# A change to a kernel

A Trainium2 kernel in Tile. Each change is traced through the code before it is run; then its result is given, and at the end why.

## The inputs

From the reference program:

~~~python
D_MODEL = 1024
BATCH = 1
SEQ = 512
DEPTH = 2
CHUNK = 64
N_META = 16
N_A_LAYERS = DEPTH // 2
N_B_LAYERS = DEPTH - N_A_LAYERS
D_RNN = 3 * D_MODEL // 2
N_LRU_BLOCKS = 16
LRU_BLOCK = D_RNN // N_LRU_BLOCKS
LRU_C = 8.0
CONV_A_WIDTH = 4
N_FOX_HEADS = 16
FOX_HEAD_DIM = D_MODEL // N_FOX_HEADS
Q_BLOCK = 128
D_FF = ((8 * D_MODEL // 3 + 255) // 256) * 256
CONV_F_WIDTH = 3
DN_ALPHA = (2 * DEPTH) ** 0.25
DN_BETA = (8 * DEPTH) ** -0.25
LN_EPS = 1e-5
kernel_name = "yoco_rglru_fox_convffn_deepnorm"
_drawn_inputs = setup_inputs
def setup_inputs(seed: int = 0) -> dict:
    key = jax.random.key(seed)
    ks = jax.random.split(key, 24)
    f32 = jnp.float32
    d = D_MODEL
    def nrm(k, shape, scale):
        return jax.random.normal(k, shape, f32) * scale
    u = jax.random.uniform(ks[9], (N_A_LAYERS, D_RNN), f32, 0.9, 0.999)
    a0 = u ** (1.0 / LRU_C)
    lam = jnp.log(a0) - jnp.log1p(-a0)
    kv_w = jnp.concatenate([
        nrm(ks[11], (d, d), d ** -0.5),
        nrm(ks[12], (d, d), d ** -0.5 * DN_BETA),
        nrm(ks[13], (d, N_FOX_HEADS), d ** -0.5),
    ], axis=1)
    return {
        "x": nrm(ks[0], (BATCH, SEQ, d), 1.0),
        "meta": nrm(ks[1], (N_META, d), 1.0),
        "a_w_in": nrm(ks[2], (N_A_LAYERS, d, 2 * D_RNN), d ** -0.5),
        "a_conv_w": nrm(ks[3], (N_A_LAYERS, CONV_A_WIDTH, D_RNN), CONV_A_WIDTH ** -0.5),
        "a_conv_b": nrm(ks[4], (N_A_LAYERS, D_RNN), 0.02),
        "a_w_r": nrm(ks[5], (N_A_LAYERS, N_LRU_BLOCKS, LRU_BLOCK, LRU_BLOCK), LRU_BLOCK ** -0.5),
        "a_b_r": nrm(ks[6], (N_A_LAYERS, D_RNN), 0.02),
        "a_w_i": nrm(ks[7], (N_A_LAYERS, N_LRU_BLOCKS, LRU_BLOCK, LRU_BLOCK), LRU_BLOCK ** -0.5),
        "a_b_i": nrm(ks[8], (N_A_LAYERS, D_RNN), 0.02),
        "a_lambda": lam,
        "a_w_out": nrm(ks[10], (N_A_LAYERS, D_RNN, d), D_RNN ** -0.5 * DN_BETA),
        "kv_w": kv_w,
        "kv_f_b": jax.random.uniform(ks[14], (N_FOX_HEADS,), f32, 1.0, 4.0),
        "b_w_in": nrm(ks[15], (N_B_LAYERS, d, 2 * d), d ** -0.5),
        "b_w_out": nrm(ks[16], (N_B_LAYERS, d, d), d ** -0.5 * DN_BETA),
        "f_w_in": nrm(ks[17], (DEPTH, d, 2 * D_FF), d ** -0.5),
        "f_conv_w": nrm(ks[18], (DEPTH, CONV_F_WIDTH, 2 * D_FF), CONV_F_WIDTH ** -0.5),
        "f_conv_b": nrm(ks[19], (DEPTH, 2 * D_FF), 0.02),
        "f_w_out": nrm(ks[20], (DEPTH, D_FF, d), D_FF ** -0.5 * DN_BETA),
        "ln1_g": 1.0 + nrm(ks[21], (DEPTH, d), 0.02),
        "ln1_b": nrm(ks[22], (DEPTH, d), 0.02),
        "ln2_g": 1.0 + nrm(ks[23], (DEPTH, d), 0.02),
        "ln2_b": nrm(jax.random.fold_in(key, 99), (DEPTH, d), 0.02),
    }
def setup_inputs(seed=0):
    import zlib
    import numpy as np
    out = dict(_drawn_inputs(seed))
    spreads = {}
    factors = {'a_b_r': 64.0,
     'a_b_i': 58.895,
     'kv_f_b': 166.704,
     'f_conv_b': 6.282,
     'kv_w': 3.006,
     'b_w_in': 4.486,
     'b_w_out': 3.584}
    for name, (base, spread) in spreads.items():
        noise = np.random.default_rng([zlib.crc32(name.encode()), seed]).standard_normal(out[name].shape)
        drawn = base * np.exp(spread * noise) if base else spread * noise
        out[name] = __import__('jax').numpy.asarray(drawn.astype(out[name].dtype))
    for name, factor in factors.items():
        out[name] = (out[name] * factor).astype(out[name].dtype)
    return out
~~~

## The kernel

This version passes the check below. Parts that the changes do not touch are left out, as marked.

~~~python
import math
from contextlib import ExitStack
import concourse.bass as bass
import concourse.tile as tile
from concourse import mybir
from concourse._compat import with_exitstack
F32 = mybir.dt.float32
F32R = mybir.dt.float32r
AF = mybir.ActivationFunctionType
ALU = mybir.AluOpType
AX = mybir.AxisListType
D, SEQ, META = 1024, 512, 16
T = SEQ + META
RNN, FF, HEADS, HD = 1536, 2816, 16, 64
KD, KR, KF = D // 128, RNN // 128, FF // 128
ALPHA = 4.0 ** 0.25
EPS = 1e-5
PAD = 4
SLOT = PAD + T
NG, NL = 45, 3
AHEAD, EARLY, URGENT = 50, 200, 200
BEFORE = "g0 g0 g1 g1"
SUMMED = "p1 p1"
STARTED = "v1 p1 p1"
PLAN = [
    "- v1 v1 v1", "v1 p2 p2 p2", "g2 p2 g2 -", "p3 p3 p3 p3", "- g3 g3 p4", "p4 g4 p4 p4", "v2 v2 v2 v2", "v2 g4 p5 p5",
    "p5 p5 g5 g5", "p6 p6 p6 p6", "v3 v3 v3 v3+p7", "v3 g6 p7 p7", "p7 - g6 g7", "g7 e e e", "e e e e", "- e e e"]
LRU_W = 960
LRU_AT = {"00": 0, "11": 128, "22": 256, "2": 384, "1": 416, "mid": 544, "12": 672, "10": 704, "mid lo": 832}
ORDER = "S0 G0 R3 R4 G1 R5 L0 S1 R6 G2 R7 L1 G3 R8 S2 G4 R9 E0 E1 E2 L2 F0 G5 F1 R10 F2 R11 S3 G6 L3 " \
    "E3 E4 E5 G7 F3 G8 F4 F5 G9 E6 E7 E8 F6 F7 F8 G10 E9 F9 G11 E10 F10 E11 F11"
P_ACW, P_ACB, P_BR, P_BI, P_LAM = 0, 48, 60, 72, 84
P_FC = 96
P_LN = P_FC + 2 * 4 * 44
NPRM = P_LN + 2 * 4 * 8
class Slot:
    def __init__(self, ap):
        self.f, self.r = ap.bitcast(F32), ap.bitcast(F32R)
class Memory:
    def __init__(self, pool, n, name):
        self.pool, self.idle, self.count, self.name = pool, list(range(n)), 0, name
    def take(self, dtype):
        p = Place()
        p.owner, p.i = self, self.idle.pop(0)
        self.count += 1
        p.ap = self.pool.tile([128, 2 * SLOT], dtype, tag=f"{self.name}{p.i}", bufs=1, name=f"{self.name}_{self.count}")
        p.slots = [Slot(p.ap[:, :SLOT]), Slot(p.ap[:, SLOT:])]
        return p
class Place:
    def __getitem__(self, j):
        return self.slots[j]
    def free(self):
        self.owner.idle.append(self.i)
@with_exitstack
def trunk(ctx: ExitStack, tc: tile.TileContext, d, out):
    nc = tc.nc
    const = ctx.enter_context(tc.tile_pool(name="const", bufs=1))
    psum = ctx.enter_context(tc.tile_pool(name="psum", bufs=1, space=bass.MemoryType.PSUM))
    mem, loads = Memory(const, NG, "g"), Memory(const, NL, "l")
    turn, reserved = [0], set()
    def fresh_bank(i):
        return psum.tile([128, 512], F32, tag=f"b{i}", bufs=1, name="bank")
    def bank():
        while turn[0] % 8 in reserved:
            turn[0] += 1
        turn[0] += 1
        return fresh_bank((turn[0] - 1) % 8)
    prm = const.tile([128, NPRM], F32, name="prm")
    cst = const.tile([128, 272], F32, name="cst")
    small = const.tile([128, 176], F32, name="small")
    shifts = const.tile([128, 2 * KD], F32, name="shifts")
    ones = const.tile([128, 128], F32, name="ones")
    fb = const.tile([128, HEADS], F32, name="fb")
    ident, tri = cst[:, 0:128], cst[:, 128:256]
    eps = small[:, 36:37]
    def col(i):
        return prm[:, i:i + 1]
    line, late = [None], [None]
    def kept(x, engine):
        if line[0]:
            tc.stamp_issue_order_token(x.ins, line[0] + engine)
        return x
    def tt(eng, o, a, b, op):
        return kept(eng.tensor_tensor(o, a, b, op=op), "v" if eng is nc.vector else "p")
    def stt(o, a, s, b, op0, op1):
        return kept(nc.vector.scalar_tensor_tensor(o, in0=a, scalar=s, in1=b, op0=op0, op1=op1), "v")
    def act(o, i, f, order=None, **k):
        x = nc.scalar.activation(o, i, f, **k)
        if order:
            tc.stamp_issue_order_token(x.ins, order)
            return x
        return kept(x, "a")
    def in_line(f):
        def run(*a, **k):
            line[0] = "norm"
            x = f(*a, **k)
            line[0] = None
            return x
        return run
    class Weights:
        def __init__(self, ap, per=8, width=128, pool=None, pool_step=1, soon=AHEAD):
            self.ap, self.per, self.width, self.pool, self.pool_step, self.soon = ap, per, width, pool, pool_step, soon
            self.live = {}
        def lows(self, n):
            by_pool = self.pool is not None and n >= self.pool and (n - self.pool) % self.pool_step == 0
            return nc.gpsimd if by_pool else nc.vector
        def get(self, i, engine=None):
            n = i // self.per
            if n not in self.live:
                w = self.per * self.width
                raw, hi, lo = loads.take(F32), mem.take(F32R), mem.take(F32R)
                with tc.high_priority(EARLY):
                    nc.sync.dma_start(raw.ap[:, :w], self.ap[n])
                with tc.high_priority(self.soon):
                    line[0] = late[0]
                    kept(nc.scalar.copy(hi.ap[:, :w], raw.ap[:, :w]), "a")
                    tt(engine or self.lows(n), lo.ap[:, :w], raw.ap[:, :w], hi.ap[:, :w].bitcast(F32), ALU.subtract)
                    line[0] = None
                raw.free()
                self.live[n] = hi, lo
            hi, lo = self.live[n]
            s = slice((i % self.per) * self.width, (i % self.per + 1) * self.width)
            return hi.ap[:, s], lo.ap[:, s]
        def ahead(self, n):
            for i in range(n):
                self.get(i * self.per)
        def drop(self, upto):
            for n in sorted(self.live):
                if (n + 1) * self.per <= upto:
                    for p in self.live.pop(n):
                        p.free()
    def mm(ps, w, x, first, last):
        nc.tensor.matmul(ps, lhsT=w, rhs=x, start=first, stop=last)
    def turned(ps, x):
        nc.tensor.transpose(ps, x, ident[:x.shape[0], :x.shape[0]])
    def project(ps, W, base, xs, cols, n=None, k0=0, between={}):
        n = n or len(xs)
        for k, x in enumerate(xs, k0):
            if k in between:
                between[k]()
            wh, wl = W.get(base + k)
            xh, xl = x[0].r[:, cols], x[1].r[:, cols]
            mm(ps, wh, xh, k == 0, False)
            mm(ps, wh, xl, False, False)
            mm(ps, wl, xh, False, k == n - 1)
    def keep_warm(bank, n):
        for _ in range(n):
            nc.tensor.matmul(bank[:, 384:512], lhsT=ones, rhs=ones, start=True, stop=True)
    def project_all(units, xs, between={}, warm=None):
        n = len(xs)
        for k, x in enumerate(xs):
            if k in between:
                between[k]()
            if warm and k == 0:
                keep_warm(*warm)
            for ps, W, base, cols in units:
                project(ps, W, base, [x], cols, n, k)
    def split(p, src, cols, rows=slice(0, 128), func=AF.Copy, **k):
        act(p[0].r[rows, cols], src, AF.Copy)
        tt(nc.vector, p[1].r[rows, cols], src, p[0].f[rows, cols], ALU.subtract)
    def split_half(p, src, cols):
        act(p[0].r[:, cols], src, AF.Copy, scale=0.5)
        stt(p[1].r[:, cols], src, 0.5, p[0].f[:, cols], ALU.mult, ALU.subtract)
    def tok(a, n):
        return slice(PAD + a, PAD + a + n)
    A = slice(PAD, SLOT)
# ... lines 167 to 179 left out
    def log1p_series(o, e, t1, t2):
        nc.vector.tensor_scalar(t1, e, 2.0, None, op0=ALU.add)
        nc.vector.reciprocal(t2, t1)
        tt(nc.vector, t1, e, t2, ALU.mult)
        tt(nc.vector, t2, t1, t1, ALU.mult)
        nc.vector.tensor_scalar(o, t2, 1.0 / 15.0, None, op0=ALU.mult)
        for n in (13, 11, 9, 7, 5, 3):
            stt(o, o, 1.0 / n, t2, ALU.add, ALU.mult)
        stt(o, o, 1.0, t1, ALU.add, ALU.mult)
        nc.vector.tensor_scalar(o, o, 2.0, None, op0=ALU.mult)
    m8, p4 = small[:, 0:12], small[:, 12:24]
    def decay_rates():
        lam = prm[:, P_LAM:P_LAM + KR]
        w0, w1, w2, w3 = (small[:, 40 + 12 * i:52 + 12 * i] for i in range(4))
        act(w0, lam, AF.Abs)
        act(w0, w0, AF.Exp, scale=-1.0)
        log1p_series(w3, w0, w1, w2)
        nc.vector.tensor_scalar(w1, lam, -1.0, 0.0, op0=ALU.mult, op1=ALU.max)
        tt(nc.vector, w1, w1, w3, ALU.add)
        nc.vector.tensor_scalar(m8, w1, -8.0, None, op0=ALU.mult)
        nc.vector.tensor_scalar(p4, w1, 4.0, None, op0=ALU.mult)
        nc.sync.dma_start(cst, d["cst"])
        nc.sync.dma_start(fb, d["fb"])
# ... lines 203 to 214 left out
    def norm_shifts():
        for i in range(2):
            b = prm[:, P_LN + 32 * i + 8:P_LN + 32 * i + 16]
            nc.vector.tensor_scalar(shifts[:, KD * i:KD * i + KD], b, ALPHA, None, op0=ALU.mult)
    class Norm:
        open = rest = shifted = None
        short = False
        def __init__(self, old, old32, halves, layer, which, tail, keep=True):
            self.old, self.old32, self.halves, self.tail, self.keep = old, old32, halves, tail, keep
            self.base = P_LN + (layer * 4 + which * 2) * 8
            self.rp, self.banks, self.script = None, {}, "fff|fm|f|f|f|fsss|fsss|fsssssssss".split("|")
        def r(self, m, c):
            return self.rp[m // 2][m % 2].f[:, c]
# ... lines 228 to 254 left out
        def begin_all(self, m):
            if self.rp is None:
                self.rp = [mem.take(F32) for _ in range(KD // 2)]
            for t0, n in self.halves:
                c = tok(t0, n)
                r = self.r(m, c)
                hi, lo = self.old[m].slots
                nc.gpsimd.tensor_tensor(r, hi.f[:, c], lo.f[:, c], op=ALU.add)
                nc.gpsimd.tensor_scalar(r, r, ALPHA, 0.0, op0=ALU.mult, op1=ALU.add)
        def take(self, r, m, ps):
            if self.shifted is None:
                tt(nc.vector, r, r, ps, ALU.add)
            else:
                i = KD * self.shifted + m
                stt(r, r, shifts[:, i:i + 1], ps, ALU.add, ALU.add)
        def sum(self, m, h, ps):
            t0, n = self.halves[h]
            self.take(self.r(m, tok(t0, n)), m, ps[:, :n])
        def late(self, m, h, c, ps):
            r, S = self.r(m, c), self.S[0].f[:, c]
            self.take(r, m, ps)
            tt(nc.vector, S, S, r, ALU.add)
            self.square(m, h, c)
        def center(self, h, first):
            for _ in self.centred(h, first):
                pass
        def centred(self, h, first=False):
            whole = self.short and h == 1
            t0, n = self.halves[h]
# ... lines 284 to 287 left out
            def begin():
                mean = bank()[:, :n]
                mm(mean, ones, S, True, True)
                act(s, mean, AF.Copy, scale=KD / early)
                stt(S, s, -float(early), S, ALU.mult, ALU.add)
# ... lines 293 to 312 left out
            in_line(act)(small[:, 38:39], self.X[1].f[:, c.start:c.start + 1], AF.Sqrt)
        def square(self, m, h, c, whole=False):
            r, q = self.r(m, c), self.Q[0].f[:, c]
            e = nc.vector if m >= KD - self.tail and not whole else nc.gpsimd
            if m == 0:
                act(q, r, AF.Square)
            else:
                x = (self.X[0], self.X[1], self.Q[1])[m % 3].f[:, c]
                act(x, r, AF.Square)
                tt(e, q, q, x, ALU.add)
        def places(self, h):
            n = self.halves[h][1]
            blocks = -(-n // 128)
            w = -(-n // blocks // 32) * 32
            return w, [min(i * w, n - w) for i in range(blocks)]
        def its_bank(self, i, h):
            if h == 0 and i not in self.banks:
                b = bank()
                self.banks[i] = (turn[0] - 1) % 8
                return b
            return fresh_bank(self.banks[i])
        @in_line
        def measure(self, h):
            t0 = self.halves[h][0]
            w, at = self.places(h)
            B = len(at)
# ... lines 339 to 350 left out
        def spread(self, h, new):
            chunk = in_line(self.chunk)
            yield in_line(self.begin)(h)
            for m in range(KD):
                yield chunk(h, m, new)
            yield in_line(self.lows)()
# ... lines 357 to 375 left out
        def chunk(self, h, m, new):
            t0, n = self.halves[h]
            c = tok(t0, n)
            r = self.r(m, c)
            g, b = col(self.base + m), col(self.base + 8 + m)
            stt(r, r, g, self.rstd[:, :n] if m < 2 else self.Q[0].f[:, c], ALU.mult, ALU.mult)
            p = new[m]
            act(p[0].r[:, c], r, AF.Identity, bias=b)
            self.lows()
            self.open = p[1].r[:, c], r, b, p[0].f[:, c], ALU.add, ALU.subtract
        def lows(self):
            if self.open:
                stt(*self.open)
            self.open = None
        def fresh(self):
            new = []
            for m in range(KD):
                p = mem.take(F32R)
                for s in p.slots:
                    nc.gpsimd.memset(s.f[:, :PAD], 0.0)
                new.append(p)
            return new
        def close(self):
            keep = self.keep
            for p in ([] if keep else self.rp) + [self.S, self.Q, self.X]:
                p.free()
            return self.rp if keep else None
    class LastNorm(Norm):
        def sums(self, h, parts, first, last):
            t0, n = self.halves[h]
            w, at = self.places(h)
            if first:
                self.stat, self.shift = [bank() for _ in range(2)], bank()
            for ps, x in zip(self.stat, parts):
                for i, o in enumerate(at):
                    start, stop = first and (last or i == 0), last and (first or i == len(at) - 1)
                    mm(ps[:w, i:i + 1], x.f[:, PAD + t0 + o:PAD + t0 + o + w], ones[:, 0:1], start, stop)
            mm(self.shift[:, :n], ones, parts[0].f[:, tok(t0, n)], first, last)
        @in_line
        def measure(self, h, parts=None):
            t0, n = self.halves[h]
            w, at = self.places(h)
            B = len(at)
# ... lines 419 to 441 left out
        def chunk(self, h, m, new):
            t0, n = self.halves[h]
            c = tok(t0, n)
            r = self.r(m, c)
            o = slice(t0 - META, t0 - META + n)
            stt(r, r, col(self.base + m), self.rstd[:, :n], ALU.mult, ALU.mult)
            act(r, r, AF.Identity, bias=col(self.base + 8 + m))
            if h == 1 and m >= 6:
                nc.sync.dma_start(out[m][:, o], r)
            elif m % 2:
                pair = self.rp[m // 2].ap.rearrange("p (s x) -> p s x", s=2)
                nc.sync.dma_start(out[m - 1:m + 1].rearrange("s p x -> p s x")[:, :, o], pair[:, :, c])
    def out_products(W, base, ins, norm, m, h, held={}, between={}, get=bank):
        K = len(ins)
        t0, n = norm.halves[h]
        if (m, h) in held:
            ps, k, b = held[m, h]
            reserved.remove(b)
        else:
            ps, k = get(), 0
        project(ps[:, :n], W, base + m * K, ins[k:], tok(t0, n), K, k, between)
        if h == 1:
            W.drop(base + (m + 1) * K)
        return ps
    def out_unit(W, base, ins, norm, m, h, first, final, held={}, between={}, get=bank):
        norm.add(m, h, out_products(W, base, ins, norm, m, h, held, between, get), first, final)
    def out_hold(W, base, ins, K, norm, m, h):
        t0, w = norm.halves[h]
        ps = bank()
        reserved.add((turn[0] - 1) % 8)
        project(ps[:, :w], W, base + m * K, ins, tok(t0, w), K)
        return ps, len(ins), (turn[0] - 1) % 8
    def out_last(W, base, ins, norm, first, following, held={}):
        cut = KD - norm.tail
        for m in range(cut):
            for h in range(2):
                out_unit(W, base, ins, norm, m, h, first, True, held)
        for V, n in following:
            V.ahead(n)
        norm.center(0, first)
        K = len(ins)
        for m in range(cut, KD):
            with tc.high_priority(URGENT):
                out_unit(W, base, ins, norm, m, 0, first, True, held)
            if m == cut:
                norm.center(1, first)
        norm.new = new = norm.fresh()
        norm.steps = [norm.spread(i, new) for i in range(2)]
        def step(n):
            for _ in range(n):
                next(norm.steps[0])
        hooks = {cut: {K - 1: lambda: norm.measure(0)}, cut + 1: {3: lambda: step(1), K - 1: lambda: step(2)}}
        for m in range(cut, KD):
            with tc.high_priority(URGENT):
                out_unit(W, base, ins, norm, m, 1, first, True, {}, hooks.get(m, {}))
                if m > cut and m < KD - 1:
                    step(1)
# ... lines 499 to 501 left out
    def out_short(parts, norm, following, held):
        cut, norm.short = KD - norm.tail, True
        for m in range(cut):
            if m:
                following.get((m - 1) * KD)
            for h in range(2):
                out_unit(*parts[m], norm, m, h, False, True, held)
        waiting = {}
        with tc.high_priority(URGENT):
            for m in range(cut, KD):
                waiting[m] = out_products(*parts[m], norm, m, 0, held)
                if m == cut + 1:
                    norm.center(0, False)
            norm.banks = {0: 2, 1: 3}
            reserved.update(norm.banks.values())
            for m in waiting:
                norm.add(m, 0, waiting[m], False, True)
        norm.new = norm.fresh()
        norm.steps = [norm.spread(i, norm.new) for i in range(2)]
        hooks = {1: lambda: norm.measure(0), 5: lambda: next(norm.steps[0])}
        for m in range(cut, KD):
            with tc.high_priority(URGENT):
                W, base, ins = parts[m]
                ps = out_products(W, base, ins, norm, m, 1, {}, hooks if m == KD - 1 else {})
                in_line(norm.sum)(m, 1, ps)
        reserved.clear()
        turn[0] = 4
        norm.rest = norm.centred(1)
        norm.script = "cfcfcfcc|c|f|f|fcfc|c|fmsfsf|fssssssss".split("|")
        for p in parts[KD - 1][2]:
            p.free()
        return norm.new
    def out_end(W, base, ins, norm, held):
# ... lines 535 to 537 left out
        with tc.high_priority(URGENT):
            for h in range(2):
                for m in range(KD):
                    between = {}
                    if h and m == last:
                        between[len(ins) - 1] = lambda: norm.sums(1, (norm.S[0], norm.Q[0]), True, False)
                    ps = out_products(W, base, ins, norm, m, h, held, between)
                    if m == cut:
                        norm.center(h, False)
                    if h and m == last:
                        in_line(norm.sum)(m, h, ps)
                    else:
                        norm.add(m, h, ps, False, True)
                    if h and m == 0:
                        norm.measure(0)
# ... lines 553 to 561 left out
    def rest(norm):
        first, second = norm.steps
        moves = {"f": lambda: next(first, None), "s": lambda: next(second, None),
                 "m": lambda: norm.measure(1), "c": lambda: next(norm.rest, None)}
        def before(k):
            late[0] = "norm"
            with tc.high_priority(URGENT):
                for move in norm.script[k]:
                    moves[move]()
        return {k: lambda k=k: before(k) for k in range(KD)}
    HALVES = [(0, 272), (272, 256)]
    NEED = [(14, 258), (272, 256)]
    used = {}
    def gbank(first, n):
        used[first] = used.get(first, -1) + 1
        return fresh_bank(first + used[first] % n)
# ... lines 578 to 584 left out
        def move(o, to, x, of):
            nc.sync.dma_start(o.f[to, A], x.f[of, A])
# ... lines 587 to 597 left out
    def recurrent_first():
        first = {}
        for k in range(KD):
            for m in range(3):
                for t0, n in HALVES:
                    if k == 0:
                        first[m, t0] = fresh_bank(len(first))
                    project(first[m, t0][:, :n + 4], W_rec0, 3 * k + m - k, xs[k:k + 1], slice(t0, t0 + n + 4), KD, k)
        W_rec0.drop(3 * KD)
        for m in range(3):
            recurrent_in(m, first)
# ... lines 609 to 691 left out
    def gate_bank(m, t0):
        return fresh_bank(6 + (t0 > 0)) if m == 0 else gbank(0, 4)
    def gate_gelu(m):
        o = gated_by[m].f[:, A]
        if m < KR - 2:
            act(o, o, AF.Gelu_apprx_tanh, order="lru")
    def gate_finish(m):
        q, p, o = ax[m], mem.take(F32R), gated_by[m].f[:, A]
        tt(nc.vector, q[1].f[:, A], o, q[1].f[:, A], ALU.mult)
        split(p, q[1].f[:, A], A)
        q.free()
        if m in rooms:
            place = rooms.pop(m)
            if place not in rooms.values():
                room.clear()
                place.free()
        ps_in.append(p)
# ... lines 709 to 728 left out
    def conv_ffn(layer, before, halves, norm, following):
        h, h32 = before.new, before.rp
        norm.old32, norm.shifted = h32, layer
        W, V = W_fin[layer], Weights(d[f"w_fout{layer}"])
# ... lines 733 to 735 left out
        def conv(m, v, half, ps):
            t0, n = halves[half]
            i = base + 22 * v + m
            x = ts[m][v].f[:, tok(t0, n)]
            act(x, ps[:, 2:n + 2], AF.Identity, scale=col(i + 88), bias=col(i + 132))
            stt(x, ps[:, 1:n + 1], col(i + 44), x, ALU.mult, ALU.add)
            stt(x, ps[:, 0:n], col(i), x, ALU.mult, ALU.add)
            if half == 1:
                W.drop((2 * m + v + 1) * KD)
        def part(m, v, half):
            t0, n = halves[half]
            ps = bank()
            return ps[:, :n + 2], W, (2 * m + v) * KD, slice(PAD + t0 - 2, PAD + t0 + n), ps
        def first_chunks():
            mv = [(m, v) for m in range(2) for v in range(2)]
            for half in range(2):
                units = [part(m, v, half) for m, v in mv]
                warm = (units[0][4], 4 if half else 9) if before.short else None
                project_all([u[:4] for u in units], h, {} if half else rest(before), warm)
                if half == 0:
                    for m in range(2):
                        ts[m] = mem.take(F32)
                for (m, v), u in zip(mv, units):
                    conv(m, v, half, u[0])
            before.close()
        def gated(m):
            t = ts[m]
            a, b = t[0].f[:, cols], t[1].f[:, cols]
            act(a, a, AF.Gelu_apprx_tanh)
            tt(nc.vector, b, a, b, ALU.mult)
            p = mem.take(F32R)
            split(p, b, cols)
            t.free()
            gs.append(p)
# ... lines 770 to 799 left out
    after = Norm(None, None, HALVES, 0, 1, 2, keep=False)
    after.script = "fff|f|fm|f|f|fsss|fsss|fsssssssss".split("|")
    h = conv_ffn(0, norm, HALVES, after, [(W_v0, 4), (W_k, 1), (W_q, 1)])
    R = slice(0, HEADS)
# ... lines 804 to 811 left out
    def forget():
        act(e, z, AF.Abs)
        act(e, e, AF.Exp, scale=-1.0)
        log1p_series(lg, e, t1, t2)
        stt(z, z, 0.0, lg, ALU.min, ALU.subtract)
        hi, lo = lf.ap[:, 0:80], lf.ap[:, 80:160]
        act(hi, z, AF.Copy)
        tt(nc.vector, lo, z, hi.bitcast(F32), ALU.subtract)
    def forget_sums():
        for t0, n in HALVES:
# ... lines 822 to 830 left out
            C = [cs[0].r[32 * i:32 * i + HEADS, c] for i in range(4)]
# ... lines 832 to 837 left out
    sg, sg0 = [], const.tile([128, 8, 2], F32, name="sg0")
    def gate_unit(m, half, ps=None):
# ... lines 840 to 843 left out
        if ps is None:
            ps = gbank(0, 2)
            project(ps[:, :n], W_g, m * KD, h, c)
        o = sg[m // 2][m % 2].f
        act(o[:, c], ps[:, :n], AF.Tanh, scale=0.5)
        if half == 0:
            nc.gpsimd.tensor_copy(sg0[:, m, :], o[:, tok(14, 2)])
        else:
            W_g.drop((m + 1) * KD)
    W_v = Weights(d["w_v"], per=4, width=256, pool=2, soon=80)
    VT = [(0, 16)] + [(16 + 128 * i, 128) for i in range(4)]
    V = {}
    def value_weights(quarter, k):
        return W_v.get((quarter - 1) * KD + k) if quarter else W_v0.get(k)
    def value_part(quarter, ti, ps, k):
# ... lines 859 to 861 left out
        if ti:
            xh, xl = h[k][0].r[:, c], h[k][1].r[:, c]
            mm(ps, xh, wh, k == 0, False)
            mm(ps, xl, wh, False, False)
            mm(ps, xh, wl, False, k == KD - 1)
            return
        if k:
            mm(ps[:n], xm[:, 48 * k:48 * k + n], wl, False, False)
        mm(ps, xm[:, 48 * k:48 * k + 48], wh, k == 0, k == KD - 1)
        if not k:
            mm(ps[:n], xm[:, 48 * k:48 * k + n], wl, False, False)
    def value_place(quarter, ti, ps):
        w = 256 if quarter else 256 + HEADS
        return ps[:VT[ti][1] if ti else 48, :w]
    def value_done(quarter, ti, ps):
        ch, c0 = quarter // 2, quarter % 2 * 512
        n = VT[ti][1]
        if c0 == 0:
            V[ti, ch] = mem.take(F32R)
        v = V[ti, ch].ap[:, c0:c0 + 512].rearrange("p (j x d) -> p j x d", x=4, d=64)
        hi, lo = v[:, :, 0:4:3, :], v[:, :, 1:3, :]
        def by_head(x):
            return x.rearrange("p (j h d) -> p j h d", h=2, d=64)
        if ti == 0:
            if c0 == 0:
                nc.gpsimd.memset(V[ti, ch].ap[0:48, :1024].bitcast(F32), 0.0)
            room = mem.take(F32)
            x = room.ap[:META, :ps.shape[1]]
            act(x, ps[32:48], AF.Copy)
            tt(nc.vector, x, x, ps[:n], ALU.add)
            ps = x
            y = by_head(x[:, :256])
            act(hi[0:16], y, AF.Copy)
            act(hi[32:48], y, AF.Copy)
            for i in (0, 32):
                tt(nc.vector, lo[i:i + 16], y, hi[0:16].bitcast(F32), ALU.subtract)
        else:
            y = by_head(ps[:, :256])
            act(hi, y, AF.Copy)
            tt(nc.vector, lo, y, hi.bitcast(F32), ALU.subtract)
        if quarter == 0:
            tt(nc.vector, z[:n, HEADS * ti:HEADS * ti + HEADS], ps[:, 256:], fb[:n], ALU.add)
        if ti == 0:
            room.free()
        if ti == (4 if quarter else 0):
            if quarter:
                W_v.drop(quarter * KD)
            else:
                W_v0.drop(KD)
    def value_unit(quarter, ti):
        ps = value_place(quarter, ti, gbank(0, 2))
        for k in range(KD):
            value_part(quarter, ti, ps, k)
        value_done(quarter, ti, ps)
    nc.gpsimd.memset(xm.bitcast(F32), 0.0)
    QB, KB = [[mem.take(F32R) for _ in range(2)] for _ in range(2)]
    PM, MP = mem.take(F32R), mem.take(F32R)
    top, bottom = own = [slice(0, 64), slice(64, 128)]
    for p in QB + KB:
        for hp, s in enumerate(p.slots):
            if hp:
                nc.gpsimd.memset(s.f[top, :T], 0.0)
            nc.gpsimd.memset(s.f[64 - 64 * hp:68 - 64 * hp, :T], 1.0)
    nc.gpsimd.memset(MP[0].f[0:48, 0:32], 0.0)
    for s in PM.slots:
        nc.gpsimd.memset(s.f[0:48, :T], 0.0)
    rows = [slice(0, 68), slice(0, 128)]
    pairs = {}
    def pair_unit(j, which, half, ps=None):
        if half == 0:
            if which == 0:
                pairs[j] = [None, None, mem.take(F32R)]
            pairs[j][which] = mem.take(F32R)
        t0, n = (NEED if which else HALVES)[half]
        W = W_q if which else W_k
        if ps is None:
            ps = gbank(0, 2)
            project(ps[:, :n], W, j * KD, h, tok(t0, n))
        c = slice(t0, t0 + n)
        a, lo = pairs[j][which], pairs[j][2][which]
        hi = a[1]
        act(hi.r[:, c], ps[:, :n], AF.Copy, scale=0.125 if which else 1.0)
        if which:
            stt(lo.r[:, c], ps[:, :n], 0.125, hi.f[:, c], ALU.mult, ALU.subtract)
        else:
            tt(nc.vector, lo.r[:, c], ps[:, :n], hi.f[:, c], ALU.subtract)
        if half == 0:
            return
        W.drop((j + 1) * KD)
        c = slice(14 if which else 0, T)
        b = (QB if which else KB)[j % 2]
        for hp in range(2):
            nc.sync.dma_start(b[hp].f[own[hp], c], (hi if which else lo).f[own[hp], c])
        nc.sync.dma_start(a[0].f[top, c], hi.f[top, c])
        nc.sync.dma_start(a[0].f[bottom, c], (lo if which else hi).f[top, c])
        nc.sync.dma_start(a[1].f[top, c], (lo if which else hi).f[bottom, c])
        if which:
            pairs[j][2].free()
    def pair_start(j):
        bias_rows(j)
        pair_unit(j, 0, 0)
    def bias_rows(j):
        for hp in range(2):
            r, o = 2 * j + hp, 64 - 64 * hp
            nc.sync.dma_start(QB[j % 2][hp].f[o + 2:o + 4, :T], cs[0].f[r:r + 33:32, A])
            nc.sync.dma_start(KB[j % 2][hp].f[o:o + 2, :T], cs[0].f[64 + r:97 + r:32, A])
    m0 = const.tile([2, HEADS, META], F32, name="m0")
    st0 = const.tile([2, 3, HEADS], F32, name="st0")
    mixed0 = const.tile([128, 8, 2], F32, name="mixed0")
    mixed = const.tile([128, SEQ], F32, name="mixed")
    heads = {}
    def scores(i):
        j, hp = i // 2, i % 2
        ka, qa, kb, qb = pairs[j][0], pairs[j][1], KB[j % 2], QB[j % 2]
        XY = mem.take(F32)
        Z = heads[i - 1][2] if hp else mem.take(F32)
        X, Y, Z0 = XY[0], XY[1], Z[hp]
        P = [None, X.f[:, 0:144], X.f[:, 144:416], Y.f[:, 0:400], Z0.f[:, 0:528]]
        heads[i] = (P, XY, Z)
        bk = [gbank(2, 3) for _ in range(3)]
        place = {(4, 0): (bk[0], 0), (4, 1): (bk[1], 0), (3, 0): (bk[2], 0), (2, 0): (bk[0], 240), (1, 0): (bk[1], 288), (0, 0): (bk[2], 400)}
        st = small[:, 96 + 24 * hp:96 + 24 * hp + 24]
        for ti, (t0, n) in ((4, VT[4]), (3, VT[3]), (2, VT[2]), (1, VT[1]), (0, (14, 2))):
            nk = t0 + n
            parts = [(0, nk)] if nk <= 512 else [(0, 240), (240, 288)]
            q1, q2 = qa[hp].r[:, t0:t0 + n], qb[hp].r[rows[hp], t0:t0 + n]
            sc = []
            for x, (k0, kn) in enumerate(parts):
                pb, c0 = place[ti, x]
                ps = pb[:n, c0:c0 + kn]
                ks = slice(k0, k0 + kn)
                mm(ps, q1, ka[hp].r[:, ks], True, False)
                mm(ps, q2, kb[hp].r[rows[hp], ks], False, True)
                if ti and k0 + kn == nk:
                    dg = ps[:, kn - n:kn]
                    tt(nc.vector, dg, dg, tri[:n, :n], ALU.add)
                sc.append((ps, ks))
            if ti == 0:
                act(m0[:, i, :], sc[0][0], AF.Copy)
                break
            mx, sm, rc = st[:n, ti:ti + 1], st[:n, 8 + ti:9 + ti], st[:n, 16 + ti:17 + ti]
            mx2, sm2 = st[:n, 5:6], st[:n, 13:14]
            nc.vector.tensor_reduce(mx, sc[0][0], axis=AX.X, op=ALU.max, negate=True)
            if len(sc) > 1:
                nc.vector.tensor_reduce(mx2, sc[1][0], axis=AX.X, op=ALU.max, negate=True)
                tt(nc.vector, mx, mx, mx2, ALU.min)
            act(P[ti][:, sc[0][1]], sc[0][0], AF.Exp, bias=mx, accum_out=sm)
            if len(sc) > 1:
                act(P[ti][:, sc[1][1]], sc[1][0], AF.Exp, bias=mx, accum_out=sm2)
                tt(nc.vector, sm, sm, sm2, ALU.add)
            nc.vector.reciprocal(rc, sm)
            nc.gpsimd.tensor_scalar(P[ti], P[ti], rc, 0.0, op0=ALU.mult, op1=ALU.add)
            if ti > 2:
                yield
        if hp:
            pairs[j][0].free()
            pairs[j][1].free()
        yield
    def weigh_early(i):
        P = heads[i][0]
        E1, E2 = mem.take(F32R), mem.take(F32R)
        E3 = heads[i - 1][5] if i % 2 else mem.take(F32R)
        heads[i] += (E1, E2, E3)
        b1 = gbank(5, 3)
        for ti in range(1, 5):
            turned(b1[:, (ti - 1) * 128:ti * 128], P[ti][:, 16:144])
        split(E1, b1, slice(0, 512))
        b2 = gbank(5, 3)
        for ti in range(2, 5):
            turned(b2[:, (ti - 2) * 128:(ti - 1) * 128], P[ti][:, 144:272])
        turned(b2[:, 384:512], P[4][:, 400:528])
        split(E2, b2, slice(0, 512))
    def weigh_meta(i):
        P, pm = heads[i][0], PM[i % 2]
        bm = gbank(5, 3)
        for ti in range(1, 5):
            turned(bm[0:16, (ti - 1) * 128:ti * 128], P[ti][:, 0:16])
        act(pm.r[0:16, 0:512], bm[0:16, :], AF.Copy)
        tt(nc.vector, pm.r[32:48, 0:512], bm[0:16, :], pm.f[0:16, 0:512], ALU.subtract)
    def weigh_late(i):
        P, E3 = heads[i][0], heads[i][5][i % 2]
        b3 = gbank(5, 3)
        for ti in range(3, 5):
            turned(b3[:, (ti - 3) * 128:(ti - 2) * 128], P[ti][:, 272:400])
        act(E3.r[:, 0:256], b3[:, :256], AF.Copy)
        tt(nc.vector, E3.r[:, 256:512], b3[:, :256], E3.f[:, 0:256], ALU.subtract)
        heads[i][1].free()
        if i % 2:
            heads[i][2].free()
    og = []
    def values(ti, i):
        return V[ti, i // 8].ap[:, i % 8 * 128:i % 8 * 128 + 128]
    def mix(i):
        j, hp = i // 2, i % 2
        P, XY, Z, E1, E2, E3 = heads[i]
        e3 = E3[hp].r
        o = gbank(5, 3)
        for ti, ph, pl in ((1, E1[0].r[:, 0:512], E1[1].r[:, 0:512]), (2, E2[0].r[:, 0:384], E2[1].r[:, 0:384]),
                           (4, E2[0].r[:, 384:512], E2[1].r[:, 384:512]), (3, e3[:, 0:256], e3[:, 256:512])):
            ot = o[:, (ti - 1) * 128:]
            mm(ot[:, :ph.shape[1]], values(ti, i), ph, ti == 1, False)
            mm(ot[:, :ph.shape[1]], values(ti, i), pl, False, False)
        mm(o, values(0, i)[0:48], PM[hp].r[0:48, 0:512], False, True)
        y = mixed[own[hp]]
        act(y, o[own[1 - hp], :], AF.Copy)
        tt(nc.vector, y, y, o[own[hp], :], ALU.add)
        s_out = sg[j // 2][j % 2].f
        x = s_out[own[hp], PAD + META:]
        stt(x, x, 1.0, y, ALU.add, ALU.mult)
        E1.free()
        E2.free()
        if hp:
            E3.free()
            p = mem.take(F32R)
            split_half(p, s_out[:, PAD + META:], slice(PAD + META, SLOT))
            og.append(p)
            if j % 2:
                sg[j // 2].free()
            if j % 4 == 3:
                for ti in range(1, 5):
                    V[ti, i // 8].free()
    def meta_softmax(heads):
        n = len(heads)
        hb = [2, n, META]
        x = m0[:, heads[0]:heads[0] + n, :]
        a, b, c = (st0[:, i, heads[0]:heads[0] + n] for i in range(3))
        tt(nc.vector, x, x, cst[0:2, 256:272].unsqueeze(1).broadcast_to(hb), ALU.add)
        nc.vector.tensor_reduce(a, x, axis=AX.X, op=ALU.max)
        tt(nc.vector, x, x, a.unsqueeze(2).broadcast_to(hb), ALU.subtract)
        act(x, x, AF.Exp)
        nc.vector.tensor_reduce(b, x, axis=AX.X, op=ALU.add)
        nc.vector.reciprocal(c, b)
        tt(nc.vector, x, x, c.unsqueeze(2).broadcast_to(hb), ALU.mult)
    def meta_weigh(heads):
        ps = gbank(5, 3)
        for i in heads:
            turned(ps[0:16, 2 * i:2 * i + 2], m0[:, i, :])
        pm, c = MP[0], slice(2 * heads[0], 2 * heads[-1] + 2)
        act(pm.r[0:16, c], ps[0:16, c], AF.Copy)
        tt(nc.vector, pm.r[32:48, c], ps[0:16, c], pm.f[0:16, c], ALU.subtract)
    def meta_mix(heads):
        ps = gbank(5, 3)
        for i in heads:
            mm(ps[:, 2 * i:2 * i + 2], values(0, i)[0:48], MP[0].r[0:48, 2 * i:2 * i + 2], True, True)
        js = slice(heads[0] // 2, heads[-1] // 2 + 1)
        for hp in range(2):
            o, low = (ps[own[x], 0:32].rearrange("p (j x q) -> p j x q", x=2, q=2)[:, js, hp, :] for x in (hp, 1 - hp))
            x, y = sg0[own[hp], js], mixed0[own[hp], js]
            act(y, low, AF.Copy)
            tt(nc.vector, y, y, o, ALU.add)
            stt(x, x, 1.0, y, ALU.add, ALU.mult)
    def meta_rows(j):
        split_half(og[j], sg0[:, j, :], tok(14, 2))
    W_bout = [Weights(d[f"w_bout{i}"], per) for i, per in enumerate((6, 5, 8))]
    norm, held = Norm(h, None, NEED, 1, 0, 3), {}
    def early_unit(m, half):
        out_unit(W_bout[0], 0, og[:6], norm, m, half, True, False, get=lambda: gbank(0, 2))
    def hold(m):
        held[m, 0] = out_hold(W_bout[2], -5 * KD, og[:6], KD, norm, m, 0)
    def unit(f, *a):
        return lambda: f(*a)
# ... lines 1123 to 1127 left out
    def run(names):
        for name in names:
            tasks[name].pop(0)()
# ... lines 1131 to 1143 left out
        for ti, ps in zip(tiles, vs):
# ... lines 1145 to 1169 left out
    for i in range(HEADS):
        now = PLAN[i].split()
        step = scores(i + 1) if i < HEADS - 1 else iter(range(3))
        now = [[x for x in part.split("+") if x != "-"] for part in now]
        batch = batches[i == HEADS - 1] if i in (11, HEADS - 1) else None
        if i == 12:
# ... lines 1176 to 1193 left out
        next(step)
        if i == 14:
            norm.begin_all(6)
        if i in (10, HEADS - 2):
            meta_softmax(batches[i > 10])
        run(now[3])
        if i == HEADS - 1:
            turn[0] = 2
            hold(5)
            W_bout[2].get(2 * KD)
        mix(i)
    hold(6)
    meta_rows(6)
    meta_rows(7)
    for p in [cs, PM, MP, V[0, 0], V[0, 1]] + QB + KB:
        p.free()
    for p in h:
        p.free()
    out_short([(W_bout[1], 0, og[6:])] * 5 + [(W_bout[2], -5 * KD, og)] * 3, norm, W_fin[1], held)
    halves = [(META, 256), (272, 256)]
    conv_ffn(1, norm, halves, LastNorm(None, None, halves, 1, 1, 4, keep=False), [])
def _tiles(w, order=None):
    k, m = w.shape
    return w.reshape(k // 128, 128, m // 128, 128).transpose(2, 0, 1, 3)
def _pack(t, per=8):
    n, p, c = t.shape
    return t.reshape(n // per, per, p, c).transpose(0, 2, 1, 3).reshape(n // per, p, per * c)
def _cols(v):
    return v.reshape(-1, 128).T
def _layout(i):
    import numpy as np
    a = {}
    x = np.concatenate([i["meta"], i["x"][0]], axis=0).T
    a["x"] = x.reshape(KD, 128, T)
    win = i["a_w_in"][0]
# ... lines 1229 to 1231 left out
    a["w_rec"] = _pack(t[3:].reshape(-1, 128, 128))
    lru = np.zeros((4, 2, 128, LRU_W), np.float32)
    for g in range(4):
        for t, name in enumerate(("a_w_r", "a_w_i")):
            full = np.zeros((384, 384), np.float32)
            for b in range(4):
                full[96 * b:96 * b + 96, 96 * b:96 * b + 96] = i[name][0, 4 * g + b]
# ... lines 1239 to 1248 left out
    for l in range(2):
        t = _tiles(i["f_w_in"][l])
        t = np.stack([t[:KF], t[KF:]], axis=1)
        a[f"w_fin{l}"] = _pack(t.reshape(-1, 128, 128))
        t = _tiles(i["f_w_out"][l])
        t = np.concatenate([t[:, :KF // 2].reshape(-1, 128, 128), t[:, KF // 2:].reshape(-1, 128, 128)], axis=0)
        a[f"w_fout{l}"] = _pack(t)
    kv = i["kv_w"]
    a["w_k"] = _pack(_tiles(kv[:, :D]).reshape(-1, 128, 128))
    v = kv[:, D:2 * D].reshape(KD, 128, 4, 256).transpose(2, 0, 1, 3)
    a["w_v"] = _pack(v[1:].reshape(-1, 128, 256), 4)
    a["w_v0"] = _pack(np.concatenate([v[0], kv[:, 2 * D:].reshape(KD, 128, HEADS)], axis=2), 2)
    a["w_q"] = _pack(_tiles(i["b_w_in"][0][:, :D]).reshape(-1, 128, 128))
    a["w_g"] = _pack(_tiles(i["b_w_in"][0][:, D:]).reshape(-1, 128, 128))
    t = _tiles(i["b_w_out"][0])
    a["w_bout0"] = _pack(t[:5, :6].reshape(-1, 128, 128), 6)
    a["w_bout1"] = _pack(t[:5, 6:].reshape(-1, 128, 128), 5)
    a["w_bout2"] = _pack(t[5:].reshape(-1, 128, 128))
    cols = [_cols(i["a_conv_w"][0, j]) for j in range(4)]
    cols += [_cols(i[n][0]) for n in ("a_conv_b", "a_b_r", "a_b_i", "a_lambda")]
    for l in range(2):
        cols += [_cols(i["f_conv_w"][l, j]) for j in range(3)] + [_cols(i["f_conv_b"][l])]
    for l in range(2):
        cols += [_cols(i[n][l]) for n in ("ln1_g", "ln1_b", "ln2_g", "ln2_b")]
    a["prm"] = np.concatenate(cols, axis=1)
    a["fb"] = np.broadcast_to(i["kv_f_b"], (128, HEADS))
    a["upto"] = np.triu(np.ones((128, SEQ), np.float32))
    tri = np.where(np.arange(128)[None, :] <= np.arange(128)[:, None], 0.0, -1e30)
    tri0 = np.where(np.arange(META)[None, :] <= np.arange(128)[:, None] + META - 2, 0.0, -1e30)
    a["cst"] = np.concatenate([np.eye(128), tri, tri0], axis=1).astype(np.float32)
    return {k: np.ascontiguousarray(v) for k, v in a.items()}
def kernel(**inputs):
    import numpy as _np
    import concourse.bacc as _bacc
    from concourse.bass_utils import run_bass_kernel_spmd as _run
    arrays = _layout({k: _np.asarray(v) for k, v in inputs.items()})
    nc = _bacc.Bacc("TRN2", target_bir_lowering=False, num_devices=1)
    aps = {k: nc.dram_tensor(k + "_d", v.shape, mybir.dt.from_np(v.dtype), kind="ExternalInput").ap() for k, v in arrays.items()}
    out = nc.dram_tensor("out_d", (KD, 128, SEQ), F32, kind="ExternalOutput").ap()
    with tile.TileContext(nc) as tc:
        with tc.manual_schedule(engines={mybir.EngineType.PE}):
            trunk(tc, aps, out)
    r = _run(nc, [{k + "_d": v for k, v in arrays.items()}], core_ids=[0])
    got = _np.asarray(r.results[0]["out_d"])
    return _np.ascontiguousarray(got.reshape(D, SEQ).T).reshape(1, SEQ, D)
~~~

## The check

Each version is built for the chip and then run in the instruction-level simulator with its race detector on. The run must end, and the outputs must be finite and agree with the reference within bounds. A version can fail by a data race, a semaphore race, a deadlock, NaN or inf, wrong values, a read of memory that it has not written, or a refusal by the build. The simulator fills memory that was never written with NaN and refuses most reads of bytes that still belong to an earlier tile. Tile gives a tile its slot at its first write; tiles of one tag take their slots in the order in which the code first writes them, while other ready work may be reordered; a deadlock over slots is found when the kernel is built.

## Change 1, to the kernel above

~~~diff
--- before.py
+++ after.py
@@ -883,8 +883,6 @@
         def by_head(x):
             return x.rearrange("p (j h d) -> p j h d", h=2, d=64)
         if ti == 0:
-            if c0 == 0:
-                nc.gpsimd.memset(V[ti, ch].ap[0:48, :1024].bitcast(F32), 0.0)
             room = mem.take(F32)
             x = room.ap[:META, :ps.shape[1]]
             act(x, ps[32:48], AF.Copy)
@@ -892,9 +890,10 @@
             ps = x
             y = by_head(x[:, :256])
             act(hi[0:16], y, AF.Copy)
-            act(hi[32:48], y, AF.Copy)
-            for i in (0, 32):
-                tt(nc.vector, lo[i:i + 16], y, hi[0:16].bitcast(F32), ALU.subtract)
+            tt(nc.vector, lo[0:16], y, hi[0:16].bitcast(F32), ALU.subtract)
+            v = V[ti, ch].ap[:, c0:c0 + 512].bitcast(F32)
+            for i in range(3):
+                nc.sync.dma_start(v[16 << i:32 << i], v[:16 << i])
         else:
             y = by_head(ps[:, :256])
             act(hi, y, AF.Copy)
@@ -922,9 +921,7 @@
             if hp:
                 nc.gpsimd.memset(s.f[top, :T], 0.0)
             nc.gpsimd.memset(s.f[64 - 64 * hp:68 - 64 * hp, :T], 1.0)
-    nc.gpsimd.memset(MP[0].f[0:48, 0:32], 0.0)
-    for s in PM.slots:
-        nc.gpsimd.memset(s.f[0:48, :T], 0.0)
+    nc.gpsimd.memset(MP[0].f[0:80, 0:32], 0.0)
     rows = [slice(0, 68), slice(0, 128)]
     pairs = {}
     def pair_unit(j, which, half, ps=None):
@@ -969,6 +966,9 @@
     st0 = const.tile([2, 3, HEADS], F32, name="st0")
     mixed0 = const.tile([128, 8, 2], F32, name="mixed0")
     mixed = const.tile([128, SEQ], F32, name="mixed")
+    metas = [const.tile([128, 64], F32, name=f"metas{i}") for i in range(2)]
+    apart, own_tile = (const.tile([64, SEQ], F32, name=n) for n in ("apart", "own_tile"))
+    nc.sync.dma_start(own_tile, d["own"])
     heads = {}
     def scores(i):
         j, hp = i // 2, i % 2
@@ -1010,7 +1010,8 @@
                 act(P[ti][:, sc[1][1]], sc[1][0], AF.Exp, bias=mx, accum_out=sm2)
                 tt(nc.vector, sm, sm, sm2, ALU.add)
             nc.vector.reciprocal(rc, sm)
-            nc.gpsimd.tensor_scalar(P[ti], P[ti], rc, 0.0, op0=ALU.mult, op1=ALU.add)
+            nc.gpsimd.tensor_scalar(metas[hp][:, 16 * ti - 16:16 * ti], P[ti][:, :16], rc, 0.0, op0=ALU.mult, op1=ALU.add)
+            nc.gpsimd.tensor_scalar(P[ti][:, 16:], P[ti][:, 16:], rc, 0.0, op0=ALU.mult, op1=ALU.add)
             if ti > 2:
                 yield
         if hp:
@@ -1022,22 +1023,23 @@
         E1, E2 = mem.take(F32R), mem.take(F32R)
         E3 = heads[i - 1][5] if i % 2 else mem.take(F32R)
         heads[i] += (E1, E2, E3)
+        b2 = gbank(5, 3)
+        turned(b2[:, 384:512], P[4][:, 400:528])
+        for ti in (4, 3, 2):
+            turned(b2[:, (ti - 2) * 128:(ti - 1) * 128], P[ti][:, 144:272])
+        split(E2, b2, slice(0, 512))
         b1 = gbank(5, 3)
-        for ti in range(1, 5):
+        for ti in (4, 3, 2, 1):
             turned(b1[:, (ti - 1) * 128:ti * 128], P[ti][:, 16:144])
         split(E1, b1, slice(0, 512))
-        b2 = gbank(5, 3)
-        for ti in range(2, 5):
-            turned(b2[:, (ti - 2) * 128:(ti - 1) * 128], P[ti][:, 144:272])
-        turned(b2[:, 384:512], P[4][:, 400:528])
-        split(E2, b2, slice(0, 512))
     def weigh_meta(i):
         P, pm = heads[i][0], PM[i % 2]
         bm = gbank(5, 3)
-        for ti in range(1, 5):
-            turned(bm[0:16, (ti - 1) * 128:ti * 128], P[ti][:, 0:16])
-        act(pm.r[0:16, 0:512], bm[0:16, :], AF.Copy)
-        tt(nc.vector, pm.r[32:48, 0:512], bm[0:16, :], pm.f[0:16, 0:512], ALU.subtract)
+        turned(bm[0:64, 0:128], metas[i % 2])
+        x = apart.rearrange("p (t q) -> p t q", t=4)
+        tt(nc.vector, x, bm[0:64, 0:128].unsqueeze(1).broadcast_to([64, 4, 128]), own_tile.rearrange("p (t q) -> p t q", t=4), ALU.mult)
+        act(pm.r[0:64, 0:512], apart, AF.Copy)
+        tt(nc.vector, pm.r[64:128, 0:512], apart, pm.f[0:64, 0:512], ALU.subtract)
     def weigh_late(i):
         P, E3 = heads[i][0], heads[i][5][i % 2]
         b3 = gbank(5, 3)
@@ -1061,7 +1063,7 @@
             ot = o[:, (ti - 1) * 128:]
             mm(ot[:, :ph.shape[1]], values(ti, i), ph, ti == 1, False)
             mm(ot[:, :ph.shape[1]], values(ti, i), pl, False, False)
-        mm(o, values(0, i)[0:48], PM[hp].r[0:48, 0:512], False, True)
+        mm(o, values(0, i), PM[hp].r[:, 0:512], False, True)
         y = mixed[own[hp]]
         act(y, o[own[1 - hp], :], AF.Copy)
         tt(nc.vector, y, y, o[own[hp], :], ALU.add)
@@ -1098,11 +1100,11 @@
             turned(ps[0:16, 2 * i:2 * i + 2], m0[:, i, :])
         pm, c = MP[0], slice(2 * heads[0], 2 * heads[-1] + 2)
         act(pm.r[0:16, c], ps[0:16, c], AF.Copy)
-        tt(nc.vector, pm.r[32:48, c], ps[0:16, c], pm.f[0:16, c], ALU.subtract)
+        tt(nc.vector, pm.r[64:80, c], ps[0:16, c], pm.f[0:16, c], ALU.subtract)
     def meta_mix(heads):
         ps = gbank(5, 3)
         for i in heads:
-            mm(ps[:, 2 * i:2 * i + 2], values(0, i)[0:48], MP[0].r[0:48, 2 * i:2 * i + 2], True, True)
+            mm(ps[:, 2 * i:2 * i + 2], values(0, i)[0:80], MP[0].r[0:80, 2 * i:2 * i + 2], True, True)
         js = slice(heads[0] // 2, heads[-1] // 2 + 1)
         for hp in range(2):
             o, low = (ps[own[x], 0:32].rearrange("p (j x q) -> p j x q", x=2, q=2)[:, js, hp, :] for x in (hp, 1 - hp))
@@ -1203,6 +1205,7 @@
             W_bout[2].get(2 * KD)
         mix(i)
     hold(6)
+    hold(7)
     meta_rows(6)
     meta_rows(7)
     for p in [cs, PM, MP, V[0, 0], V[0, 1]] + QB + KB:
@@ -1272,6 +1275,7 @@
         cols += [_cols(i[n][l]) for n in ("ln1_g", "ln1_b", "ln2_g", "ln2_b")]
     a["prm"] = np.concatenate(cols, axis=1)
     a["fb"] = np.broadcast_to(i["kv_f_b"], (128, HEADS))
+    a["own"] = np.kron(np.eye(4), np.ones((16, 128))).astype(np.float32)
     a["upto"] = np.triu(np.ones((128, SEQ), np.float32))
     tri = np.where(np.arange(128)[None, :] <= np.arange(128)[:, None], 0.0, -1e30)
     tri0 = np.where(np.arange(META)[None, :] <= np.arange(128)[:, None] + META - 2, 0.0, -1e30)
~~~

### Trace

1. The hunks, in the diff's order.
 - `value_done`: the memset of `V[ti, ch].ap[0:48]` goes. Rows 0:16 get hi and lo, and three DMAs on `nc.sync` copy rows 0:16 to 16:32, 0:32 to 32:64 and 0:64 to 64:128.
 - Memsets: `MP[0]` is zeroed over 0:80 and the memset of `PM` goes.
 - Constants: two `metas` tiles [128, 64], `apart` and `own_tile` [64, 512], all F32 in `const`, and a load from `d["own"]`.
 - `scores`: the first 16 columns, scaled, go to `metas[hp]`, and the rest stay in place.
 - `weigh_early`: b2 is now made before b1 (tags b5 to b7).
 - `weigh_meta`: one transpose of `metas`, a masked broadcast multiply, then hi in rows 0:64 and lo in rows 64:128.
 - `mix`, `meta_weigh`, `meta_mix`: 128 rows in place of 48; lo at 64:80; 80 rows in place of 48.
 - Tail: `hold(7)` is added.
 - `_layout`: `a["own"]` is added.

2. Are all 128 rows of `V[0, ch]` written before `mix` reads them? For quarter 0, c0 = 0 and v covers columns 0:512. Trip i=0 has destination 16:32 and source 0:16, i=1 has 32:64 and 0:32, i=2 has 64:128 and 0:64. Quarter 1 does columns 512:1024 of the same tile, and quarters 2 and 3 do `V[0, 1]`. Rows 0:16 are full: hi takes x = 0 and 3, lo takes x = 1 and 2. `values` reads at most column 7·128+128 = 1024. Each DMA reads what the previous one wrote, and the Trainium skill's DMA page says the queue alone does not order that. Here the accesses are to one Tile tile, so Tile puts the completion waits in. Source and destination rows are disjoint, and rebinding `v` leaves the views `hi` and `lo` alone. The access closes.

3. Is `metas` complete and correctly indexed? For ti=4 the columns are 48:64, for ti=3 32:48, for ti=1 0:16, and ti=0 breaks earlier. All of 0:64 is written over 128 rows, with `rc` also 128 rows. `P[ti][:, 16:]` begins where the transposes begin, at columns 16, 144, 272 and 400. Head i+2 reuses `metas[i % 2]` in iteration i+1, after `mix(i)`, which needs the `PM` made by `weigh_meta(i)`. The reuse is a tracked WAR.

4. Is the mask right? `kron(eye(4), ones((16, 128)))` has shape 64 × 512, as `own_tile` has. Row 16t+r is one in columns 128t to 128t+127. After the transpose, bm row 16(ti-1)+r holds P[ti] column r over the queries. So `apart` puts each tile's probabilities in its own column block and zeros elsewhere. V row p is meta row p mod 16, so 64 hi rows and 64 lo rows sum to the old product. `turned(bm[0:64, 0:128], metas[...])` takes a 128-row input with the full identity and gives 64 × 128.

5. Operand legality. The multiply has one PSUM input and one SBUF input, and writes SBUF. The subtraction reads `apart` and `pm.f[0:64]`, both starting in quadrant 0, and writes at 64. The memset removed from `PM` is covered, since rows 0:64 and 64:128 over 0:512 are all rewritten before the matmul. GpSimd touches only SBUF. These close.

6. `MP`: zeros in 0:80, hi in 0:16, lo in 64:80. V rows 64:80 equal rows 0:16, because 64 mod 16 = 0. Rows 16:64 multiply finite V by zero. The product is right.

7. `weigh_early`: b2 gets 384:512, then 256:384, 128:256, 0:128; b1 gets 384:512 down to 0:128. The transposes write disjoint column ranges and nothing accumulates in either bank. The values are the same.

8. `hold(7)`: does it disturb the banks? With `turn[0] = 2`, `hold(5)` takes 2, `hold(6)` 3, `hold(7)` 4. Its weights are index -40+56 = 16, chunk 2, which is fetched already. In `out_short`, ten units for m = 0 to 4 skip 2, 3 and 4 and take 5, 6, 7, 0, 1 twice. The turn then stands at 2 mod 8. Units 5 and 6 unreserve banks 2 and 3, leaving {4}. `norm.center(0, False)` at m = 6 then calls `bank()` and receives bank 2, which still holds `waiting[5]`; its `norm.add` comes later in the code. Before the change the ten units ended at 7 and the mean took bank 0.

9. Is step 8 a cycle? The mean's first write needs `waiting[5]` released. In the printed `late`, the read of ps is `take(r, m, ps)`, on r and ps, while the next operation on S needs the centring. The release could precede the mean only if that r does not need the centring and VectorE's work is reordered so. `add`, `centred` and the order they stamp are partly left out, so this stays a possible deadlock, not an established one.

10. Space, in bytes per partition. A place is 2 × 532 × 4 = 4256. `idle.pop(0)` and `append` rotate the places first in first out, so all 45 g tags and 3 l tags come into use: 48 × 4256 = 204288. The printed const tiles are:
 - prm: NPRM = 96+352+64 = 512, so 2048
 - cst 1088, small 704, shifts 64, ones 512, fb 64
 - sg0 64, m0 1024, st0 192, mixed0 64, mixed 2048

 These sum to 7872. The passing total is 212160.

11. The Trainium skill's SBUF page gives 224 KiB active less 16 KiB of descriptor scratch, about 208 KiB, which is 212992. The passing code leaves 832 bytes at most, and any const tile in the left-out lines only lowers that. This agrees with `NG = 45`: one more place would not fit.

12. Growth: `metas` 2 × 256 = 512, `apart` 2048, `own_tile` 2048, in all 4608. A 64-row tile reserves its bytes on all partitions. The new total is 216768, over 212992 by 3776. Does anything shrink? `NG`, `NL`, `SLOT` and the other const tiles are unchanged, and the hunks remove no tiles. Each new tile has its own name and therefore its own slot in `const`, which stays open for the whole kernel. Nothing makes room.

13. Weighing. The value, mask and coverage arithmetic is sound. Two concerns remain: the mean placed on bank 2 behind an unread partial product, possible only, and the SBUF total, which exceeds the usable space on every schedule. The second rests on plain sizes and is met when the build places the pools. The one doubt is the "about" in the 208 KiB figure; a limit near 212 KiB would be needed to escape. The forecast is that the build refuses the kernel for lack of SBUF space.

Verdict before the run: the build refuses it (chance of passing: 8 in 100).

### Result

The version was refused by the build.

~~~text
ValueError: Not enough space for pool "const" with 211.6875 kb per partition, max_allocated=0 in MemoryType.SB. There was 207.8740234375 kb per partition left
  Pool allocated at kernel.py:57
  line 1294, in kernel: trunk(tc, aps, out)
~~~

## Trying a fix

Steps 10 to 12 found it: 216768 bytes are the message's 211.6875 kb for pool "const"; 207.8740234375 kb is 212863, 3905 fewer. `own_tile` can hold one column per tile, and `apart` can borrow `mixed`. Step 8's bank 2 clash is moved too.

~~~diff
--- before.py
+++ after.py
@@ -508,4 +508,5 @@
                 out_unit(*parts[m], norm, m, h, False, True, held)
         waiting = {}
+        turn[0] = 5
         with tc.high_priority(URGENT):
             for m in range(cut, KD):
@@ -968,5 +969,5 @@
     mixed = const.tile([128, SEQ], F32, name="mixed")
     metas = [const.tile([128, 64], F32, name=f"metas{i}") for i in range(2)]
-    apart, own_tile = (const.tile([64, SEQ], F32, name=n) for n in ("apart", "own_tile"))
+    apart, own_tile = mixed[top], const.tile([64, 4], F32, name="own_tile")
     nc.sync.dma_start(own_tile, d["own"])
     heads = {}
@@ -1038,5 +1039,5 @@
         turned(bm[0:64, 0:128], metas[i % 2])
         x = apart.rearrange("p (t q) -> p t q", t=4)
-        tt(nc.vector, x, bm[0:64, 0:128].unsqueeze(1).broadcast_to([64, 4, 128]), own_tile.rearrange("p (t q) -> p t q", t=4), ALU.mult)
+        tt(nc.vector, x, bm[0:64, 0:128].unsqueeze(1).broadcast_to([64, 4, 128]), own_tile[:, :].unsqueeze(2).broadcast_to([64, 4, 128]), ALU.mult)
         act(pm.r[0:64, 0:512], apart, AF.Copy)
         tt(nc.vector, pm.r[64:128, 0:512], apart, pm.f[0:64, 0:512], ALU.subtract)
@@ -1276,5 +1277,5 @@
     a["prm"] = np.concatenate(cols, axis=1)
     a["fb"] = np.broadcast_to(i["kv_f_b"], (128, HEADS))
-    a["own"] = np.kron(np.eye(4), np.ones((16, 128))).astype(np.float32)
+    a["own"] = np.kron(np.eye(4), np.ones((16, 1))).astype(np.float32)
     a["upto"] = np.triu(np.ones((128, SEQ), np.float32))
     tri = np.where(np.arange(128)[None, :] <= np.arange(128)[:, None], 0.0, -1e30)
~~~

Dropping 4096 bytes and adding at most 32 gives 212704, which leaves 159 under the limit. `mixed[top]` is used only within `weigh_meta` and `mix`, so tracked dependencies order the reuse. The mean takes bank 5, whose last reader is traced earlier, and the second-half products take 6, 7 and 0. What remains is the left-out normalisation and scheduling order, where a slot deadlock could still hide. Chance of passing: 80 in 100.

The patched version passed the check.

The run confirms that the pool now fits and that the check passes; the patched version was not run on a chip. The patch cures the fault for the check. It adds one ordering: the multiply in `weigh_meta` must now follow the latest even head's reads of `mixed[top]` in `mix`, which are on VectorE too. The hunk `turn[0] = 5` was not run alone, so its need is unproven. "The mean takes bank 5" and "take 6, 7 and 0" assume no further `bank()` call in left-out lines, and "used only within `weigh_meta` and `mix`" assumes no other use of `mixed` there.

## Why change 1 failed

The deciding rule is that a pool must fit in the space left per partition, and it comes from the message. The Trainium skill's SBUF page supports the size with about 208 KiB usable. What protected these lines before the change was a margin of 703 bytes under the message's limit. The two `metas` tiles alone would still have fitted in it; a full-width `apart` or `own_tile` would not.

On a chip. The build refuses this version, so no program exists and nothing reaches a chip.

The trace in hindsight. The forecast before the first run was right, and steps 10 to 12 decided it. The limit in step 11 was taken from a rounded page figure, so step 12 measured an excess of 3776 where the message's own limit gives 3905. The exact match of the total settles that no left-out line adds to the pool and that all 48 places count.

The bank placement in step 8 recounts correctly. Its consequence, in step 9, rests on the left-out `add` and `centred` and was not run: the build refused the failing version for space, and the patched version gives the mean bank 5 through `turn[0] = 5`.

To carry over. When a change adds constant tiles to a kernel whose pool is nearly full, add every tile's free-dimension bytes, whatever its row count, and compare the total with the usable space per partition. When it adds a held bank, recount which bank the next `bank()` call returns.
